# A change to a kernel

A Trainium2 kernel in raw Bass. Each change is traced through the code before it is run; then its result is given, and at the end why.

## The inputs

From the reference program:

~~~python
D_MODEL = 1024
BATCH = 1
SEQ = 512
DEPTH = 2
DEC_BATCH = 1
DEC_SEQ = 64
PAST_LEN = 128
CHUNK = 64
Q_BLOCK = 128
DSA_Q_BLOCK = 32
NORM_EPS = 1e-6
SUBLN_EPS = 1e-5
N_EVEN = (DEPTH + 1) // 2
N_ODD = DEPTH // 2
MLA_HEADS = 8
MLA_NOPE = 128
MLA_ROPE = 64
MLA_V = 128
Q_LORA = 384
KV_LORA = 256
ROPE_THETA = 10000.0
MLA_SCALE = (MLA_NOPE + MLA_ROPE) ** -0.5
DIFF_HEADS = 8
DIFF_DIM = 64
DIFF_SCALE = DIFF_DIM ** -0.5
DIFF_QK = DIFF_HEADS * 2 * DIFF_DIM
DSA_HEADS = 8
DSA_DIM = 128
DSA_W = DSA_HEADS * DSA_DIM
DSA_SCALE = DSA_DIM ** -0.5
IDX_HEADS = 8
IDX_DIM = 64
IDX_SCALE = IDX_DIM ** -0.5 * IDX_HEADS ** -0.5
DSA_TOPK = 256
NUM_BUCKETS = 32
MAX_DISTANCE = 128
REL_HEADS = 8
D_FF = -(-8 * D_MODEL // (3 * 256)) * 256
IN_EVEN = Q_LORA + KV_LORA + MLA_ROPE + 3 * DIFF_QK
SPLIT_EVEN = [Q_LORA, Q_LORA + KV_LORA, Q_LORA + KV_LORA + MLA_ROPE,
              Q_LORA + KV_LORA + MLA_ROPE + DIFF_QK, Q_LORA + KV_LORA + MLA_ROPE + 2 * DIFF_QK]
~~~

The reference program's inputs, by name, type and shape:

~~~text
x_prompt: float32 [1, 512, 1024]
x_sample: float32 [1, 64, 1024]
cache_mla_ckv: float32 [1, 1, 128, 256]
cache_mla_kpe: float32 [1, 1, 128, 64]
cache_diff_k: float32 [1, 1, 128, 8, 128]
cache_diff_v: float32 [1, 1, 128, 8, 128]
cache_dsa_k: float32 [1, 1, 128, 8, 128]
cache_dsa_v: float32 [1, 1, 128, 8, 128]
cache_dsa_kidx: float32 [1, 1, 128, 64]
g_attn_even: float32 [1, 1024]
w_in_even: float32 [1, 1024, 3776]
g_q_lora: float32 [1, 384]
w_q_up: float32 [1, 384, 1536]
g_kv_lora: float32 [1, 256]
w_kv_up: float32 [1, 256, 2048]
lambda_q1: float32 [1, 64]
lambda_k1: float32 [1, 64]
lambda_q2: float32 [1, 64]
lambda_k2: float32 [1, 64]
g_diff_subln: float32 [1, 128]
w_out_even: float32 [1, 2048, 1024]
g_attn_odd: float32 [1, 1024]
w_in_odd: float32 [1, 1024, 3656]
w_out_odd: float32 [1, 1024, 1024]
rel_bias_table: float32 [32, 8]
g_ffn: float32 [2, 1024]
w_gate: float32 [2, 1024, 2816]
w_up: float32 [2, 1024, 2816]
w_down: float32 [2, 2816, 1024]
g_final: float32 [1024]
~~~

## The kernel

This version passes the check below. Parts that the changes do not touch are left out, as marked.

~~~python
import math
from contextlib import ExitStack
import numpy as np
import concourse.bass as bass
from concourse import mybir
F32 = mybir.dt.float32
F32R = mybir.dt.float32r
BF16 = mybir.dt.bfloat16
ALU = mybir.AluOpType
ACT = mybir.ActivationFunctionType
P = 128
D = 1024
# ... lines 13 to 19 left out
QT = SEQ // P
TOK_TILES = QT + 1
NORM_EPS, SUBLN_EPS = 1e-6, 1e-5
HEADS = 8
# ... lines 24 to 31 left out
IDX_SCALE = IDX_DIM ** -0.5 * HEADS ** -0.5
LAM_INIT = 0.8 - 0.6 * math.exp(-0.3 * 0)
BUCKETS, MAX_DISTANCE = 32, 128
TOPK_PROMPT = min(256, SEQ // 4)
TOPK_SAMPLE = min(256, (PAST + DEC) // 4)
D_FF = 2816
FT = D_FF // P
PARTS = (12, 10)
# ... lines 40 to 46 stand in the diff
TAKEN = -3.0e38
BIAS_W = SEQ + DEC + PAST
REL = SEQ + P
class Order:
    def __init__(self):
        self.names = []
        self.index = {}
    def add(self, *name):
        self.index[name] = len(self.names)
        self.names.append(name)
    def at(self, *name):
        return self.index[name]
    def made(self, *name):
        return self.index[name] + 1
def kind_of(h):
    return ("mla", "diff", "dsa")[h // HEADS]
# ... lines 63 to 66 left out
def finished_pair(h):
    first = 0 if h < 16 else 16
    return h - 2 if h % 2 == 0 and h > first else None
def out_tile(h, s):
    first = 0 if h < 16 else 16
    p = h - 2 - h % 2
    if p < first:
        return None
    if kind_of(p) == "diff":
        return (p, s) if h % 2 else None
    if h % 2:
# ... lines 78 to 91 stand in the diff
    unit_cols, unit_end = {}, {}
    begins = []
    used_up = set()
    acc_pair, acc_prev, last_user = {}, {}, {}
    s_bank, s_prev = {}, {}
    def unit(*name, cols=UNIT, end=None, in_slot=False):
# ... lines 98 to 103 left out
    def group(*name, use=None):
        acc_pair[name] = use if use is not None else 1 - acc_pair.get(acc.names[-1] if acc.names else None, 1)
# ... lines 106 to 108 left out
    def scores(name, bank, last={}):
        sc.add(*name)
        s_bank[name] = bank
        s_prev[name] = last.get(bank)
        last[bank] = sc.made(*name)
    def plan_prologue(g):
        if kind_of(g) == "mla":
            unit("kv", g, cols=2 * KLT * P, end=("v", g))
            unit("pe", g, cols=2 * QLT * P, end=("ps", g))
            unit("q", g, cols=QLT * P, end=("q", g))
            for w in ("k", "v", "pe", "ps", "q"):
                group(w, g)
            jobs.add("k", g)
            jobs.add("q", g)
        else:
# ... lines 124 to 127 left out
            jobs.add("q", g)
            jobs.add("k", g)
            tr.add("kc", g)
            tr.add("k", g)
    def plan_burst(p):
        for half in range(2):
            unit("wo", p, half, end=("wo", p, 4 * half + 3))
        for m in range(DT):
            group("wo", p, m)
    def plan_attention(h):
# ... lines 138 to 142 left out
        for s in range(SLOTS):
            finished = []
            c = chunks(g)[s] if g is not None else None
# ... lines 146 to 151 left out
                tr.add("v", h)
                tr.add("v5", h)
                if h % 16:
                    group("pv", h - 1, use=SHORT)
            if s == 2:
# ... lines 157 to 162 stand in the diff
            if s == 7 and g is not None and kind_of(g) != "mla":
                tr.add("kc", g)
                tr.add("k", g)
            if c:
                what, k0, k1, total = c
                if k0 == 0 and what not in ("v", "ps") or (k0 == 0 and what == "v" and kind_of(g) != "mla"):
                    if kind_of(g) != "mla":
# ... lines 170 to 172 left out
                    elif what == "k":
                        unit("kv", g, cols=2 * KLT * P, end=("v", g), in_slot=True)
                    else:
                        unit("pe", g, cols=2 * QLT * P, end=("ps", g), in_slot=True)
                if k1 == total:
                    group(what, g, use=LONG)
                    if kind_of(g) != "mla":
# ... lines 180 to 187 stand in the diff
                    unit("wo", pair_out, m // 4, end=("wo", pair_out, m + 3), in_slot=True)
                if m % 4 == 3:
                    finished.append(("wo", pair_out, m // 4))
                group("wo", pair_out, m, use=SHORT)
            begins.append((("slot", h, s), len(units.names) - 1, set(used_up)))
# ... lines 193 to 195 left out
        if p is not None and kind_of(p) == "diff":
            jobs.add("o", p)
            jobs.add("o", p + 1)
    def plan_tail(h):
        if kind_of(h) == "diff":
            group("bs", h)
        jobs.add("o", h - 1)
        jobs.add("o", h)
# ... lines 204 to 240 left out
    for i in range(4):
        unit("qi", i, end=("qi", i))
        group("qi", i)
        jobs.add("qi", i)
    unit("ki", cols=DT * (IDX_DIM + HEADS), end=("ki",))
    group("ki")
    tr.add("kic")
    for t in range(TOK_TILES):
        tr.add("ki", t)
# ... lines 250 to 253 left out
    for t in IDX_TILES:
        for hh in range(HEADS):
# ... lines 256 to 264 left out
            tr.add("y", t, c)
    unit_dmas = {n: 1 for n in units.names}
    unit_dmas[("kp",)] = 3
    for n in units.names:
        if n[0] == "pe":
            unit_dmas[n] = 3 * QLT
# ... lines 271 to 279 stand in the diff
        run[slot] += 16 * unit_dmas[n]
        raw_value[n] = run[slot]
    splits, nxt = {}, AHEAD
    for place, last_begun, used in begins:
        splits[place] = []
        while (nxt < len(units.names) and nxt <= last_begun + AHEAD
               and (before_in_slot[units.names[nxt]] is None or before_in_slot[units.names[nxt]] in used)):
# ... lines 287 to 298 left out
    with ctx:
# ... lines 300 to 306 left out
        def sb(name, shape, dt=F32):
            off = cursor[0]
            cursor[0] += size(shape, dt)
            return at(name, shape, dt, off)
        def overlay(start, *specs):
            out = []
            for name, shape, dt in specs:
                out.append(at(name, shape, dt, start))
                start += size(shape, dt)
# ... lines 316 to 324 stand in the diff
        WH.append(wh)
        WL.append(wl)
        RSTD = sb("RSTD", [P, NT])
        sq_off = cursor[0]
        SQ, SACC = sb("SQ", [P, NT]), sb("SACC", [P, NT])
        IDN, ONES = sb("IDN", [P, P]), sb("ONES", [P, P])
        IDB = sb("IDB", [P, P], BF16)
        MROW, MONE = sb("MROW", [P, P], BF16), sb("MONE", [P, CHUNK], BF16)
        NG = 5 * DT + QLT + KLT + 1
        GV = sb("GV", [P, NG])
        GSUB = sb("GSUB", [P, 1])
        LAM = sb("LAM", [P, 4])
        NLAM = sb("NLAM", [P, 1])
        STAT = sb("STAT", [P, 2, 16])
        SEED = sb("SEED", [P, 1])
        shared = cursor[0]
        RSTDQ = sb("RSTDQ", [P, NT])
        arena = cursor[0]
        PTh, PTl = sb("PTh", [P, QT, SEQ], F32R), sb("PTl", [P, QT, SEQ], F32R)
        PSh, PSl = sb("PSh", [P, 2, DEC], F32R), sb("PSl", [P, 2, DEC], F32R)
        PR0 = sb("PR0", [P, 2, SEQ])
        SX0 = sb("SX0", [P, SEQ])
        mix_off = cursor[0]
        MIXh, MIXl = sb("MIXh", [P, 2, NT], F32R), sb("MIXl", [P, 2, NT], F32R)
        BO = sb("BO", [P, 2, NT])
        second = cursor[0]
        PR1 = sb("PR1", [P, 2, SEQ])
        SX1 = sb("SX1", [P, SEQ])
# ... lines 353 to 378 left out
        (SEL, WIDX, TOP8), end3 = overlay(
            extras2, ("SEL", [P, 3 * P + 2 * P + 4 * P + 192], BF16), ("WIDX", [P, TOK_TILES, HEADS], F32),
# ... lines 381 to 386 left out
        (GR, OH, VROW, TAB), e = overlay(
            extras2, ("GR", [NG, P], F32), ("OH", [BUCKETS, REL], F32), ("VROW", [HEADS, REL], F32),
            ("TAB", [BUCKETS, HEADS], F32))
# ... lines 390 to 394 left out
        (KIF, KIC, KIh, KIl), e = overlay(
            arena, ("KIF", [P, TOK_TILES, IDX_DIM + HEADS], F32), ("KIC", [P, P], F32),
# ... lines 397 to 405 left out
        assert max(end, end3, end6, end7) <= nc.sbuf_usable_end, (end, end3, end6, end7, nc.sbuf_usable_end)
        def pb(name, cols):
            return ctx.enter_context(nc.psum_tensor(name, [P, cols], F32))
        ACC = [pb("ACC0", 1024), pb("ACC1", 1024)]
        SS, TT = pb("S", 1024), pb("T", 1024)
# ... lines 411 to 417 stand in the diff
        s_done, s_free = sem("s_done"), sem("s_free")
        job_hi, job_lo = sem("job_hi"), sem("job_lo")
        pe_hi, pe_lo = sem("pe_hi"), sem("pe_lo")
        x_in = [sem(f"x_in{i}") for i in range(XPARTS)]
        id_in, c_in, b_in, lam_in, rope_in, cc_in = (sem(n) for n in ("id_in", "c_in", "b_in", "lam_in", "rope_in", "cc_in"))
        x_turned, x_taken, kp_done, kp_taken = (sem(n) for n in ("x_turned", "x_taken", "kp_done", "kp_taken"))
        qg_hi, v_st, v_ld = sem("qg_hi"), sem("v_st"), sem("v_ld")
        bias_in, kc_in, vc_in = [sem(f"bias_in{i}") for i in range(2)], sem("kc_in"), sem("vc_in")
        kf_out, vf_out, lat_out, kif_out, y_out = (sem(n) for n in ("kf_out", "vf_out", "lat_out", "kif_out", "y_out"))
        chain = sem("dve_chain")
        setup_c, setup_d = sem("setup_c"), sem("setup_d")
        xg_hi, xg_lo, sq_done, sacc = sem("xg_hi"), sem("xg_lo"), sem("sq_done"), sem("sacc")
        sum_done, sum_read, rt_done, rstd_done = (sem(n) for n in ("sum_done", "sum_read", "rt_done", "rstd_done"))
        lat_sq, qg_lo = sem("lat_sq"), sem("qg_lo")
        exp_done, sum_inverse, p_scaled, p_mixed = sem("exp_done"), sem("sum_inverse"), sem("p_scaled"), sem("p_mixed")
        pt_hi = sem("pt_hi")
        b_sq, rb_sqrt, o_norm, rope_sum = sem("b_sq"), sem("rb_sqrt"), sem("o_norm"), sem("rope_sum")
        sco_done, late_weighed, late_sco, sel_done = (sem(n) for n in ("sco_done", "late_weighed", "late_sco", "sel_done"))
        kidx_hi, kidx_lo = sem("kidx_hi"), sem("kidx_lo")
        sg_done, h_out, h_hi, h_lo = (sem(n) for n in ("sg_done", "h_out", "h_hi", "h_lo"))
        y_done, y_root, y_rstd = sem("y_done"), sem("y_root"), sem("y_rstd")
        y_taken = [sem(f"y_taken{c}") for c in range(2)]
        lam_dot, lam_exp, lat_ready, lat_root, rb_recip = (
            sem(n) for n in ("lam_dot", "lam_exp", "lat_ready", "lat_root", "rb_recip"))
# ... lines 442 to 479 left out
        def lo_count(u):
            return sum(not by_pool(n) for n in units.names[:u + 1])
# ... lines 482 to 496 left out
        def _(sp):
# ... lines 498 to 500 left out
            def unit_loads(name):
# ... lines 502 to 510 left out
                if w == "ki":
                    return [(0, IDX_DIM + HEADS, tiles(w_odd, 0, DT, ODD_IDX + HEADS * IDX_DIM, IDX_DIM + HEADS))]
                g = name[1]
                hh = g % HEADS
                if w in ("q", "k", "v") and kind_of(g) != "mla":
                    src, first = (w_even, EVEN_LAT) if kind_of(g) == "diff" else (w_odd, 0)
                    return [(0, P, tiles(src, 0, DT, first + "qkv".index(w) * HEADS * HD + hh * HD, HD))]
                if w == "q":
                    return [(0, P, tiles(a["w_q_up"][0], 0, QLT, hh * (HD + ROPE), HD))]
                if w == "kv":
                    return [(0, 2 * P, tiles(a["w_kv_up"][0], 0, KLT, hh * 2 * HD, 2 * HD))]
                if w == "wo":
                    src = a["w_out_even"][0] if g < 16 else a["w_out_odd"][0]
                    return [(0, 4 * P, tiles(src, (g % 16) * P, 2, name[2] * 4 * P, 4 * P))]
            def raw_view(name, off, n):
                v = RAW[slot_of[name]][:, 0:unit_cols[name]]
                per = {"kv": KLT, "wo": 2}.get(name[0], unit_cols[name] // P)
                if name[0] == "ki":
                    per = DT
                return v.rearrange("p (k m) -> p k m", k=per)[:, :, off:off + n]
            def load_unit(*name):
# ... lines 532 to 537 stand in the diff
                    for k in range(QLT):
                        rows = wq[k * P:(k + 1) * P, :].rearrange("p (h c) -> p h c", c=HD + ROPE)
                        pe = rows[:, name[1]:name[1] + 2, HD:HD + ROPE]
                        dst = raw[:, k * P:(k + 1) * P].rearrange("p (h c) -> p h c", h=2)
                        dsw = raw[:, (QLT + k) * P:(QLT + k + 1) * P].rearrange("p (h c) -> p h c", h=2)
                        sp.dma_start(dst, pe).then_inc(loaded, 16)
                        sp.dma_start(dsw[:, :, 0:half], pe[:, :, half:ROPE]).then_inc(loaded, 16)
                        sp.dma_start(dsw[:, :, half:ROPE], pe[:, :, 0:half]).then_inc(loaded, 16)
                    return
                for off, n, src in unit_loads(name):
                    sp.dma_start(raw_view(name, off, n), src).then_inc(loaded, 16)
            def load_x(i):
                c = slice(i * D // XPARTS, (i + 1) * D // XPARTS)
                sp.dma_start(XT[:, 0:QT, c], a["x_prompt"][0][:, c].rearrange("(t p) d -> p t d", p=P)).then_inc(x_in[i], 16)
                sp.dma_start(XT[0:DEC, QT, c], a["x_sample"][0][:, c]).then_inc(x_in[i], 16)
# ... lines 553 to 559 left out
            sp.dma_start(COS[:, :], a["cos"]).then_inc(rope_in, 16)
            sp.dma_start(SIN[:, :], a["sin"]).then_inc(rope_in, 16)
            sp.dma_start(CCK[:, 0:KV_LORA], a["cache_mla_ckv"][0, 0]).then_inc(cc_in, 16)
            for o in (0, ROPE):
                sp.dma_start(CCK[:, KV_LORA + o:KV_LORA + o + ROPE], a["cache_mla_kpe"][0, 0]).then_inc(cc_in, 16)
            sp.wait_ge(acc_free, acc.made("vrow"))
            sp.dma_start(scratch["vrow"], VROW[:, :]).then_inc(v_st, 16)
            for i in Q_LATS:
                load_unit("lat", i)
            sp.wait_ge(v_st, 16)
            sp.dma_start(scratch["bias"][:, :, 0:REL],
                         bass.AP(scratch["vrow"].tensor, 0, [[REL, HEADS], [0, P], [1, REL]])).then_inc(v_ld, 16)
# ... lines 572 to 578 left out
            def store_keys(g):
                sp.wait_ge(t_free, tr.made("v5", g))
                dst = ("diff_k", "dsa_k")[kind_of(g) == "dsa"]
                c = slice((g % HEADS) * HD, (g % HEADS + 1) * HD)
                sp.dma_start(outs[dst + "_prompt"][:, c].rearrange("(t p) d -> p t d", p=P), KF[:, 0:QT, :]).then_inc(kf_out, 16)
                sp.dma_start(outs[dst + "_sample"][:, c], KF[0:DEC, QT, :]).then_inc(kf_out, 16)
                dst = ("diff_v", "dsa_v")[kind_of(g) == "dsa"]
                sp.dma_start(outs[dst + "_prompt"][:, c].rearrange("(t p) d -> p t d", p=P), VF[:, 0:QT, :]).then_inc(vf_out, 16)
                sp.dma_start(outs[dst + "_sample"][:, c], VF[0:DEC, QT, :]).then_inc(vf_out, 16)
            def attention(h):
                g = None if last_of_layer(h) else h + 1
                for s in range(SLOTS):
                    if g is not None:
                        unit_begin(load_unit, g, chunks(g)[s])
                    if out_tile(h, s) and out_tile(h, s)[1] % 4 == 0:
                        load_unit("wo", out_tile(h, s)[0], out_tile(h, s)[1] // 4)
                if kind_of(h) != "mla" and g is not None:
                    store_keys(h)
            def ffn(layer):
                wg, wu, wd = a["w_gate"][layer], a["w_up"][layer], a["w_down"][layer]
                done = 0
                for part, n in enumerate(PARTS):
                    u0 = units.at("g", layer, part, 0)
                    vg = wg.rearrange("(k p) m -> p k m", p=P)
                    vu = wu.rearrange("(k p) m -> p k m", p=P)
                    if part == 0:
# ... lines 605 to 611 stand in the diff
                            ).then_inc(raw_in[slot_at(u0 + j)], 16)
                    u0 = units.at("d", layer, part, 0, 0)
                    with sp.Fori(0, DT // 2) as i:
                        for j in range(4):
# ... lines 616 to 622 stand in the diff
                            ).then_inc(raw_in[slot_at(u0 + j)], 16)
                    done += n
            prologue(0)
            for h in LAYER_HEADS[0]:
                attention(h)
            for half in range(2):
                load_unit("wo", 14, half)
# ... lines 630 to 633 left out
            load_unit("ki")
            sp.wait_ge(xg_lo, XFIN * 3)
            for o in (0, IDX_DIM):
                sp.dma_start(KIC[:, o:o + IDX_DIM], a["cache_dsa_kidx"][0, 0]).then_inc(cc_in, 16)
# ... lines 638 to 640 left out
            for half in range(2):
                load_unit("wo", 22, half)
            store_keys(23)
            ffn(1)
            for t in range(TOK_TILES):
                for taken in y_taken:
                    sp.wait_ge(taken, t + 1)
                dst = outs["y_prompt"][t * P:(t + 1) * P, :] if t < QT else outs["y_sample"]
                sp.dma_start(dst, YT[0:rows_of(t), t, :]).then_inc(y_out, 16)
            sp.wait_ge(lat_out, 16 * 4)
            sp.wait_ge(kf_out, 16 * 2 * 16)
            sp.wait_ge(vf_out, 16 * 2 * 16)
            sp.wait_ge(kif_out, 16 * 2)
            sp.wait_ge(y_out, 16 * TOK_TILES)
# ... lines 655 to 733 left out
        def _(pe):
# ... lines 735 to 763 left out
            def project_x(name, wname, k0, k1, norm, m=P, stride=P):
# ... lines 765 to 770 left out
                if k1 == DT:
                    ins.then_inc(acc_done, 1)
# ... lines 773 to 785 left out
            def squares_sum(name, lats, first):
                out = open_pair(name)
                for n, i in enumerate(lats):
                    pe.wait_ge(lat_sq, first + n + 1)
                    ins = ones_sum(out, SQL[:, i, :], n == 0, n == len(lats) - 1)
                ins.then_inc(acc_done, 1)
# ... lines 792 to 796 left out
            pe.transpose(out[0:P, 0:NG], GR[0:NG, :], IDN[0:NG, 0:NG]).then_inc(acc_done, 1)
# ... lines 798 to 801 left out
            pe.matmul(out[0:HEADS, SEQ:REL], TAB[:, :], OH[:, SEQ:REL], start=True, stop=True).then_inc(acc_done, 1)
            for i in KV_LATS:
                open_pair("lat", i)
            for m in range(DT):
# ... lines 806 to 808 left out
                for i in KV_LATS:
                    wh, wl = unit_ready("lat", i)
                    ins = k_tile(pair(acc.at("lat", i)), wh, wl, m * P, P, XGh[:, m, :], XGl[:, m, :], m == 0, m == DT - 1)
                    if m == DT - 1:
                        ins.then_inc(acc_done, 1)
# ... lines 814 to 831 left out
            def latents_to_tokens():
                pe.wait_ge(lat_ready, jobs.made("ckv", KLT - 1))
# ... lines 834 to 840 left out
            def latent_product(name, wname, first_col, stride, k0, k1, total, xh, xl, width):
# ... lines 842 to 845 left out
                if k1 == total:
                    ins.then_inc(acc_done, 1)
# ... lines 848 to 877 left out
            def head_scores(h, t):
                kind, r, w = kind_of(h), rows_of(t), keys_of(t)
                qh, ql = Qh[h % 2], Ql[h % 2]
                if t == 0:
                    pe.wait_ge(job_lo, max(jobs.made("q", h), jobs.made("k", h)))
# ... lines 883 to 887 left out
                if kind == "diff":
# ... lines 889 to 891 left out
                    for i, (left, right) in enumerate(((qh, Kh), (qh, Kl), (ql, Kh))):
                        for m in range(2):
                            rows, out = slice(DIFF_DIM * m, DIFF_DIM * (m + 1)), S[s_bank["s", h, t, m]]
                            ins = pe.matmul(out[0:r, 0:w], left[rows, qc], right[rows, kc], start=(i == 0), stop=(i == 2))
                            if i == 2:
                                ins.then_inc(s_done, 1)
# ... lines 898 to 901 left out
                else:
# ... lines 903 to 911 left out
                    if kind == "dsa" and t > 0:
                        first, n = sel_cols(t)
# ... lines 914 to 927 left out
                    ins.then_inc(s_done, 1)
# ... lines 929 to 939 left out
            def weighted_values(h):
                out = open_pair("pv", h)
                pe.wait_ge(t_free, tr.made("p", h, QT))
                pe.wait_ge(job_lo, jobs.made("v", h))
# ... lines 944 to 951 left out
                ins.then_inc(acc_done, 1)
            def subnorm_sum(h):
                out = open_pair("bs", h)
                pe.wait_ge(b_sq, h - 7)
                ones_sum(out, SQ).then_inc(acc_done, 1)
            def output_tile(p, m):
                out = open_pair("wo", p, m)
                wh, wl = unit_ready("wo", p, m // 4)
                if m == 0:
                    pe.wait_ge(job_lo, jobs.made("o", p + 1))
                for k in range(2):
                    ins = k_tile(out, wh, wl, k * 4 * P + (m % 4) * P, P, MIXh[:, k, :], MIXl[:, k, :], k == 0, k == 1)
                ins.then_inc(acc_done, 1)
# ... lines 965 to 986 left out
            def ffn(layer):
                norm = 2 * layer + 1
                for part, n in enumerate(PARTS):
                    u0, a0 = units.at("g", layer, part, 0), acc.at("g", layer, part, 0)
                    def gate_or_up(i, j, first=False):
                        out = pair(a0 + j)
                        pe.wait_ge(w_lo, lo_count(u0 + j) + 4 * i)
# ... lines 994 to 999 left out
                        ins.then_inc(acc_done, 1)
# ... lines 1001 to 1008 left out
                    u0, a0, k_half = units.at("d", layer, part, 0, 0), acc.at("d", layer, part, 0), n // 2
                    h0 = hidden_made(layer, part) - n
                    with pe.Fori(0, DT // 2) as i:
                        for j in range(2):
                            out = pair(a0 + j)
                            pe.wait_ge(acc_free, a0 + j - 1 + 2 * i)
                            for half in range(2):
                                u = u0 + 2 * j + half
                                pe.wait_ge(h_lo, FREE + h0 + (half + 1) * k_half)
                                pe.wait_ge(w_lo, lo_count(u) + 4 * i)
# ... lines 1019 to 1022 left out
                                ins.then_inc((w_used, acc_done)[half], 1)
# ... lines 1024 to 1031 left out
            def prologue(g):
                if kind_of(g) == "mla":
                    latents_to_tokens()
                    pe.wait_ge(job_lo, jobs.made("ckv", KLT - 1))
# ... lines 1036 to 1058 left out
            pe.wait_ge(acc_free, acc.made("ki"))
# ... lines 1060 to 1063 left out
            pe.wait_ge(job_lo, jobs.made("qi", 3))
# ... lines 1065 to 1067 left out
            for t in IDX_TILES:
                r, w = rows_of(t), keys_of(t)
                spans = [(0, w, 0)] if t < QT else [(0, PAST, NT), (PAST, w, SEQ)]
                for pair_of in range(HEADS // 2):
                    for m in range(2):
                        pe.wait_ge(s_free, s_prev["i", t, 2 * pair_of + m])
                    for c0, c1, k0 in spans:
                        kc = slice(k0, k0 + c1 - c0)
                        for part, (left, right) in enumerate(((QIh, KIh), (QIh, KIl), (QIl, KIh))):
                            for m in range(2):
# ... lines 1078 to 1080 left out
                                if part == 2 and c1 == w:
                                    ins.then_inc(s_done, 1)
# ... lines 1083 to 1104 left out
            ins.then_inc(acc_done, 1)
# ... lines 1106 to 1109 left out
        def _(act):
            def unit_hi(name):
                n = unit_cols[name]
                slot = slot_of[name]
                act.wait_ge(raw_in[slot], raw_value[name])
# ... lines 1115 to 1117 left out
                act.activation(WH[slot][:, 0:n], RAW[slot][:, 0:n], ACT.Copy).then_inc(w_hi, 1)
# ... lines 1119 to 1121 left out
            def rotated_hi(g):
                act.wait_ge(rope_sum, g // 2 + 1)
                if g:
                    act.wait_ge(s_done, last_s(g - 1))
# ... lines 1126 to 1128 left out
            def job(*name):
                src, hi, _ = job_of(name)
                act.wait_ge(*job_source(name))
                if name[0] == "v" and kind_of(name[1]) != "mla":
                    act.wait_ge(vc_in, 16 * (name[1] - 7))
                room = job_room(name)
                if room:
                    act.wait_ge(*room)
                if name == ("o", 0):
                    act.wait_ge(lat_out, 16 * 4)
                act.activation(hi, src, ACT.Copy).then_inc(job_hi, 1)
# ... lines 1140 to 1202 left out
            def cached_keys_hi(g):
                act.wait_ge(t_done, tr.made("kc", g))
                if g:
                    act.wait_ge(s_done, last_s(g - 1))
                act.activation(Kh[:, NT:NK], T[tr.at("kc", g) % 2][:, 0:P], ACT.Copy).then_inc(pt_hi, 1)
            def exponents(h, t):
# ... lines 1209 to 1214 left out
                for m in range(maps(h)):
                    act.wait_ge(s_free, sc.made("s", h, t, m))
# ... lines 1217 to 1223 left out
            def turned_hi(h, t):
                out = T[tr.at("p", h, t) % 2]
                act.wait_ge(t_done, tr.made("p", h, t))
                if h:
                    act.wait_ge(acc_done, acc.made("pv", h - 1))
# ... lines 1229 to 1234 left out
            def b_square(h):
                act.wait_ge(acc_free, acc.made("pv", h))
                if h > 8:
                    act.wait_ge(acc_done, acc.made("bs", h - 1))
# ... lines 1239 to 1242 left out
            def attention(h):
                g, p = None if last_of_layer(h) else h + 1, finished_pair(h)
                for s in range(SLOTS):
                    c = chunks(g)[s] if g is not None else None
# ... lines 1247 to 1249 left out
                        exponents(h, s)
                        scale_probs(h, s)
                    if s == 2:
                        if h % 16 and kind_of(h - 1) == "diff":
                            b_square(h - 1)
# ... lines 1255 to 1266 stand in the diff
                    b_root(p)
                    job("o", p)
                    job("o", p + 1)
            def tail(h, norm):
                if kind_of(h) == "diff":
                    b_square(h)
                    b_root(h - 1)
                job("o", h - 1)
                job("o", h)
                begin("wo", h - 1, 0)
                for m in range(DT):
                    if m == 4:
                        begin("wo", h - 1, 1)
                    x_tile(m, norm, GOFF[norm], (acc_free, acc.made("wo", h - 1, m)))
            def ffn(layer):
                norm = 2 * layer + 2
                root(2 * layer + 1)
                for part, n in enumerate(PARTS):
                    u0, d0 = units.at("g", layer, part, 0), units.at("d", layer, part, 0, 0)
                    a0, da = acc.at("g", layer, part, 0), acc.at("d", layer, part, 0)
                    h0 = hidden_made(layer, part) - n
                    if part:
                        act.wait_ge(acc_done, acc.made("d", layer, 0, DT - 1))
                    with act.Fori(0, n // 2) as i:
                        for j in range(4):
                            u = u0 + j + AHEAD
                            slot = slot_at(u)
                            act.wait_ge(raw_in[slot], raw_value[units.names[u]] + 16 * i)
                            act.wait_ge(acc_done, a0 + j + 4 * i)
                            act.activation(WH[slot][:, :], RAW[slot][:, :], ACT.Copy).then_inc(w_hi, 1)
# ... lines 1297 to 1304 left out
                    def down(i, is_last=False):
                        for j in range(4):
# ... lines 1307 to 1309 left out
                            else:
                                slot = slot_at(u)
                                act.wait_ge(raw_in[slot], raw_value[units.names[u]] + 16 * i)
                                if j % 2 == 0:
                                    act.wait_ge(acc_done, da + j // 2 + 2 * i)
# ... lines 1315 to 1317 left out
                                act.activation(WH[slot][:, 0:c], RAW[slot][:, 0:c], ACT.Copy).then_inc(w_hi, 1)
# ... lines 1319 to 1343 left out
            act.wait_ge(acc_free, acc.made("ki"))
# ... lines 1345 to 1348 left out
            act.wait_ge(t_free, tr.made("ki", QT))
# ... lines 1350 to 1352 left out
            for t in IDX_TILES:
                for hh in range(HEADS):
                    r, w = rows_of(t), keys_of(t)
                    act.wait_ge(s_done, sc.made("i", t, hh))
# ... lines 1357 to 1363 left out
                    if t in LATE_TILES:
                        if late == 0:
                            act.wait_ge(sco_done, len(EARLY_TILES) * HEADS)
                        if late >= 2:
                            act.wait_ge(late_sco, late - 1 + (t == QT))
                        act.wait_ge(s_free, sc.made("i", t, hh))
# ... lines 1370 to 1390 left out
        def _(dve):
# ... lines 1392 to 1396 left out
            def unit_lo(name):
# ... lines 1398 to 1403 left out
                dve.tensor_tensor(WL[slot][:, 0:n], RAW[slot][:, 0:n], WH[slot][:, 0:n].bitcast(F32),
                                  ALU.subtract).then_inc(w_lo, 1)
# ... lines 1406 to 1408 left out
            def evacuate(name, write):
                dve.wait_ge(acc_done, acc.made(*name))
# ... lines 1411 to 1432 left out
            def latent_mean(name, width, dst):
                dve.wait_ge(acc_done, acc.made(name))
# ... lines 1435 to 1443 left out
            dve.wait_ge(acc_done, acc.made("gv"))
# ... lines 1445 to 1449 left out
            dve.wait_ge(acc_done, acc.made("vrow"))
            dve.tensor_scalar(VROW[:, :], pair(acc.at("vrow"))[0:HEADS, 0:REL], 1.0 / DIFF_SCALE, None, ALU.mult).then_inc(acc_free, 1)
# ... lines 1452 to 1508 left out
            def write_projection(g, what):
                kind = kind_of(g)
                out = pair(acc.at(what, g))
                dve.wait_ge(acc_done, acc.made(what, g))
                if what == "pe":
                    dve.wait_ge(job_lo, jobs.made("q", g) if g else jobs.made("kpe"))
                if what == "ps":
                    dve.wait_ge(job_lo, jobs.made("k", g))
# ... lines 1517 to 1559 left out
            def take_values(h):
                dve.wait_ge(t_done, tr.made("v", h))
                if h:
                    dve.wait_ge(job_lo, jobs.made("v", h - 1))
# ... lines 1564 to 1573 left out
            def row_maxima(h, t):
# ... lines 1575 to 1579 left out
                for m in range(maps(h)):
                    name = ("s", h, t, m)
                    src = S[s_bank[name]]
                    dve.wait_ge(s_done, sc.made(*name))
# ... lines 1584 to 1616 left out
            def take_output(h):
                dve.wait_ge(acc_done, acc.made("pv", h))
                if h % 16 >= 2:
                    dve.wait_ge(job_lo, jobs.made("o", h - 2))
                dve.tensor_copy(BO[:, h % 2, :], pair(acc.at("pv", h))[:, 0:NT]).then_inc(acc_free, 1)
            def b_mean(h):
                dve.wait_ge(acc_done, acc.made("bs", h))
# ... lines 1624 to 1636 left out
            def select_rounds(tiles, k0, k1):
# ... lines 1638 to 1641 left out
                if k0 == 0 and tiles == LATE_TILES:
                    dve.wait_ge(late_sco, len(LATE_TILES) * HEADS + 1)
# ... lines 1644 to 1652 left out
            def write_selection(tiles):
                for t in tiles:
                    first, n = sel_cols(t)
# ... lines 1656 to 1693 left out
                        evacuate(("wo", *out_tile(h, s)), add_to_x(out_tile(h, s)[1]))
# ... lines 1695 to 1710 left out
            def ffn(layer):
                norm = 2 * layer + 2
                rstd(2 * layer + 1)
                for part, n in enumerate(PARTS):
                    u0, d0 = units.at("g", layer, part, 0), units.at("d", layer, part, 0, 0)
                    a0, da = acc.at("g", layer, part, 0), acc.at("d", layer, part, 0)
                    h0 = hidden_made(layer, part) - n
                    with dve.Fori(0, n // 2) as i:
                        for j in range(4):
# ... lines 1720 to 1722 left out
                            dve.tensor_tensor(WL[slot][:, :], RAW[slot][:, :], WH[slot][:, :].bitcast(F32),
                                              ALU.subtract).then_inc(w_lo, 1)
                            dve.wait_ge(acc_done, a0 + j + 1 + 4 * i)
# ... lines 1726 to 1731 left out
                    def down(i, is_last=False):
                        for j in range(4):
# ... lines 1734 to 1736 left out
                            else:
# ... lines 1738 to 1740 left out
                                dve.tensor_tensor(WL[slot][:, 0:c], RAW[slot][:, 0:c], WH[slot][:, 0:c].bitcast(F32),
                                                  ALU.subtract).then_inc(w_lo, 1)
                            if j % 2:
# ... lines 1744 to 1746 left out
                                dve.wait_ge(acc_done, da + q + 1 + 2 * i)
# ... lines 1748 to 1763 left out
            def prologue(g):
# ... lines 1765 to 1774 left out
                dve.wait_ge(job_lo, jobs.made("kpe"))
# ... lines 1776 to 1785 left out
            for i in range(4):
                begin("qi", i)
                if i >= 2:
                    dve.wait_ge(job_lo, jobs.made("qi", i - 2))
# ... lines 1790 to 1792 left out
            dve.wait_ge(acc_done, acc.made("ki"))
            dve.tensor_tensor(YK[0:n, 0:NT].rearrange("p (b c) -> p b c", b=2), halves(pair(acc.at("ki")))[0:n],
                              two(RSTD[0:n, :]), ALU.mult).then_inc(acc_free, 1)
# ... lines 1796 to 1802 left out
            for t in range(TOK_TILES):
                r = rows_of(t)
                dve.wait_ge(t_done, tr.made("ki", t))
                dve.tensor_copy(KIF[0:r, t, :], T[tr.at("ki", t) % 2][0:r, 0:n]).then_inc(t_free, 1)
            dve.wait_ge(t_free, tr.made("ki", QT))
# ... lines 1808 to 1810 left out
            for t in EARLY_TILES:
                r, score = rows_of(t), score_of(t)
                for hh in range(HEADS):
                    dve.wait_ge(s_free, sc.made("i", t, hh))
# ... lines 1815 to 1841 left out
            dve.wait_ge(acc_done, acc.made("sum", 4))
# ... lines 1843 to 1855 left out
        def _(pool):
# ... lines 1857 to 1863 left out
            def job(*name):
                src, hi, lo = job_of(name)
                pool.wait_ge(job_hi, jobs.made(*name))
                pool.tensor_tensor(lo, src, hi.bitcast(F32), ALU.subtract).then_inc(job_lo, 1)
# ... lines 1868 to 1896 left out
            def load_bias(h):
                if h in (8, 9):
                    pool.wait_ge(s_done, last_s(7))
# ... lines 1900 to 1902 left out
                for rows, c0, n, at_0 in ((P, 0, SEQ, P - 1), (DEC, SEQ, DEC, SEQ - 1), (DEC, SEQ + DEC, PAST, 3 * P - 1)):
                    src = bass.AP(scratch["bias"].tensor, (h % HEADS) * P * BIAS_W + at_0, [[BIAS_W - 1, rows], [1, n]])
                    pool.dma_start(MH[h % 2][0:rows, c0:c0 + n], src).then_inc(bias_in[h % 2], 16)
            def load_cached_keys(g):
                if g > 8:
                    pool.wait_ge(t_done, tr.made("kc", g - 1))
                else:
                    pool.wait_ge(s_done, last_s(g - 1))
                src = a["cache_diff_k"] if kind_of(g) == "diff" else a["cache_dsa_k"]
                pool.dma_start(KC[:, :], src[0, 0, :, g % HEADS, :]).then_inc(kc_in, 16)
            def load_cached_values(g):
                pool.wait_ge(job_lo, jobs.made("v", g - 1))
                src = a["cache_diff_v"] if kind_of(g) == "diff" else a["cache_dsa_v"]
                pool.dma_start(VF[:, TOK_TILES, :], src[0, 0, :, g % HEADS, :]).then_inc(vc_in, 16)
            def rope(g):
                pool.wait_ge(acc_free, acc.made("ps", g))
                pool.tensor_tensor(rotated(g), rotated(g), YK[:, 0:NT], ALU.add).then_inc(rope_sum, 1)
            def attention(h):
                g, p = None if last_of_layer(h) else h + 1, finished_pair(h)
                for s in range(SLOTS):
                    c = chunks(g)[s] if g is not None else None
                    if s == 2:
# ... lines 1925 to 1930 stand in the diff
                    if s == 6:
                        if h == 7:
                            load_cached_keys(8)
                        if g is not None and kind_of(g) != "mla":
                            load_cached_values(g)
                        if h == 7:
                            load_bias(8)
# ... lines 1938 to 1945 stand in the diff
                if p is not None and kind_of(p) == "diff":
                    job("o", p)
                    job("o", p + 1)
            def tail(h, norm):
                job("o", h - 1)
                job("o", h)
                begin("wo", h - 1, 0)
                begin("wo", h - 1, 1)
# ... lines 1954 to 1970 left out
            begin("kv", 0)
            job("k", 0)
# ... lines 1973 to 2061 left out
~~~

## The check

Each version is built for the chip and then run in the instruction-level simulator with its race detector on. The run must end, and the outputs must be finite and agree with the reference within bounds. A version can fail by a data race, a semaphore race, a deadlock, NaN or inf, wrong values, a read of memory that it has not written, or a refusal by the build. The simulator fills memory that was never written with NaN and refuses most reads of bytes that still belong to an earlier tile.

## Change 1, to the kernel above

~~~diff
--- before.py
+++ after.py
@@ -40,7 +40,7 @@
 EVEN_LAT = Q_LORA + KV_LORA + ROPE
 ODD_IDX = 3 * HEADS * HD
 UNIT = 8 * P
-SLOTS_ATTENTION, SLOTS_FFN = 3, 4
+SLOTS_SHARED, SLOTS_ALL = 3, 4
 AHEAD = 2
 XPARTS = 4
 BIG = -1.0e30
@@ -78,14 +78,15 @@
         return (p, s + DT // 2) if s < DT // 2 else None
     return (p, s - DT // 2) if s >= DT // 2 else None
 CHUNKS = {
-    "mla": [("q", 0, 1), ("q", 1, 2), ("q", 2, 3), ("k", 0, 1), ("k", 1, 2), ("pe", 0, 3), ("ps", 0, 3), ("v", 0, 2)],
+    "even": [("q", 0, 1), ("q", 1, 2), ("q", 2, 3), ("k", 0, 1), ("k", 1, 2), ("pe", 0, 3), ("ps", 0, 3), ("v", 0, 2)],
+    "odd": [("q", 0, 1), ("q", 1, 2), ("q", 2, 3), ("k", 0, 1), ("k", 1, 2), ("v", 0, 2), None, None],
     "full": [("q", 0, 3), ("q", 3, 6), ("q", 6, 8), ("k", 0, 3), ("k", 3, 6), ("k", 6, 8), ("v", 0, 4), ("v", 4, 8)],
 }
 SLOTS = 8
 def chunks(g):
     if kind_of(g) == "mla":
         total = {"q": QLT, "k": KLT, "v": KLT, "pe": QLT, "ps": QLT}
-        return [None if c[0] in ("pe", "ps") and g % 2 else (*c, total[c[0]]) for c in CHUNKS["mla"]]
+        return [c and (*c, total[c[0]]) for c in CHUNKS["odd" if g % 2 else "even"]]
     return [(*c, DT) for c in CHUNKS["full"]]
 def build(nc, a, outs, scratch):
     units, acc, tr, sc, jobs = Order(), Order(), Order(), Order(), Order()
@@ -157,6 +158,9 @@
                 if p is not None and kind_of(p) != "diff":
                     jobs.add("o", p)
                     jobs.add("o", p + 1)
+            if s == 3 and g is not None:
+                jobs.add("q", g)
+            if s == 4:
                 jobs.add("v", h)
             if s == 3 and h % 16 and kind_of(h - 1) == "diff":
                 group("bs", h - 1, use=SHORT)
@@ -180,8 +184,8 @@
                         finished.append((what, g))
                     elif what in ("q", "v", "ps"):
                         finished.append(({"v": "kv", "ps": "pe"}.get(what, what), g))
-                    if what in ("q", "k"):
-                        jobs.add(what, g)
+                    if what == "k":
+                        jobs.add("k", g)
             if out_tile(h, s):
                 pair_out, m = out_tile(h, s)
                 if m % 4 == 0:
@@ -271,9 +275,14 @@
         if n[0] == "kv":
             unit_dmas[n] = 1
     slot_of, before_in_slot, raw_value = {}, {}, {}
-    held, run = [None] * SLOTS_FFN, [0] * SLOTS_FFN
+    held, run = [None] * SLOTS_ALL, [0] * SLOTS_ALL
+    def any_slot(n):
+        if n[0] in ("q", "k", "v", "wo"):
+            first = 6 if n[0] == "wo" else 8
+            return first <= n[1] and n != ("wo", 14, 1) and n not in (("q", 16), ("k", 16), ("v", 16))
+        return n[0] in ("g", "u", "d")
     for n in units.names:
-        free = range(SLOTS_FFN if n[0] in "gud" else SLOTS_ATTENTION)
+        free = range(SLOTS_ALL if any_slot(n) else SLOTS_SHARED)
         slot = min(free, key=lambda x: -1 if held[x] is None else units.at(*held[x]))
         slot_of[n], before_in_slot[n] = slot, held[slot]
         held[slot] = n
@@ -316,9 +325,9 @@
             return out, start
         X = sb("X", [P, DT, NT])
         XGh, XGl = sb("XGh", [P, DT, NT], F32R), sb("XGl", [P, DT, NT], F32R)
-        RAW = [sb(f"RAW{i}", [P, UNIT]) for i in range(SLOTS_ATTENTION)]
-        WH = [sb(f"WH{i}", [P, UNIT], F32R) for i in range(SLOTS_ATTENTION)]
-        WL = [sb(f"WL{i}", [P, UNIT], F32R) for i in range(SLOTS_ATTENTION)]
+        RAW = [sb(f"RAW{i}", [P, UNIT]) for i in range(SLOTS_SHARED)]
+        WH = [sb(f"WH{i}", [P, UNIT], F32R) for i in range(SLOTS_SHARED)]
+        WL = [sb(f"WL{i}", [P, UNIT], F32R) for i in range(SLOTS_SHARED)]
         own = nc.sbuf_usable_end // 32 * 32 - 3 * size([P, UNIT], F32)
         (raw, wh, wl), e = overlay(own, ("RAW3", [P, UNIT], F32), ("WH3", [P, UNIT], F32R), ("WL3", [P, UNIT], F32R))
         RAW.append(raw)
@@ -411,7 +420,7 @@
         S, T = [SS[:, 0:512], SS[:, 512:1024]], [TT[:, 0:512], TT[:, 512:1024]]
         def sem(name):
             return ctx.enter_context(nc.semaphore(name))
-        raw_in = [sem(f"raw_in{i}") for i in range(SLOTS_FFN)]
+        raw_in = [sem(f"raw_in{i}") for i in range(SLOTS_ALL)]
         w_hi, w_lo, w_lo_pool, w_used = sem("w_hi"), sem("w_lo"), sem("w_lo_pool"), sem("w_used")
         acc_done, acc_free = sem("acc_done"), sem("acc_free")
         t_done, t_free = sem("t_done"), sem("t_free")
@@ -532,6 +541,11 @@
                 raw, loaded = RAW[slot_of[name]], raw_in[slot_of[name]]
                 if before_in_slot[name]:
                     sp.wait_ge(*lo_made(before_in_slot[name]))
+                if slot_of[name] == SLOTS_SHARED:
+                    if name[1] <= HEADS:
+                        sp.wait_ge(acc_done, acc.made("v", HEADS - 1))
+                    if 16 <= name[1] <= 18:
+                        sp.wait_ge(s_done, sc.made("i", QT, HEADS - 1))
                 if name[0] == "pe":
                     wq = a["w_q_up"][0]
                     half = ROPE // 2
@@ -605,7 +619,7 @@
                         sp.wait_ge(*lo_made(units.names[u0 - 1]))
                     with sp.Fori(0, n // 2) as i:
                         for j in range(4):
-                            sp.wait_ge(w_lo, lo_count(u0 + j) - SLOTS_FFN + 4 * i)
+                            sp.wait_ge(w_lo, lo_count(u0 + j) - SLOTS_ALL + 4 * i)
                             sp.dma_start(
                                 RAW[slot_at(u0 + j)][:, :].rearrange("p (k m) -> p k m", k=DT),
                                 (vg, vu)[j % 2][:, :, bass.ds(2 * P * i + (done + j // 2) * P, P)],
@@ -616,7 +630,7 @@
                             k = n // 2
                             r0 = (done + (j % 2) * k) * P
                             vd = wd[r0:r0 + k * P, :].rearrange("(k p) m -> p k m", p=P)
-                            sp.wait_ge(w_lo, lo_count(u0 + j) - SLOTS_FFN + 4 * i)
+                            sp.wait_ge(w_lo, lo_count(u0 + j) - SLOTS_ALL + 4 * i)
                             sp.dma_start(
                                 RAW[slot_at(u0 + j)][:, 0:k * P].rearrange("p (k m) -> p k m", k=k),
                                 vd[:, :, bass.ds(2 * P * i + (j // 2) * P, P)],
@@ -1255,12 +1269,15 @@
                         if p is not None and kind_of(p) != "diff":
                             job("o", p)
                             job("o", p + 1)
+                    if s == 3 and g is not None:
+                        job("q", g)
+                    if s == 4:
                         job("v", h)
                     if s == 7 and g is not None and kind_of(g) != "mla":
                         cached_keys_hi(g)
                     begin("slot", h, s)
-                    if c and c[2] == c[3] and c[0] in ("q", "k"):
-                        job(c[0], g)
+                    if c and c[2] == c[3] and c[0] == "k":
+                        job("k", g)
                     if c and c[0] == "ps":
                         rotated_hi(g)
                 if p is not None and kind_of(p) == "diff":
@@ -1925,6 +1942,9 @@
                         if p is not None and kind_of(p) != "diff":
                             job("o", p)
                             job("o", p + 1)
+                    if s == 3 and g is not None:
+                        job("q", g)
+                    if s == 4:
                         job("v", h)
                         if g is not None and kind_of(h) != "mla":
                             load_cached_keys(g)
@@ -1938,8 +1958,8 @@
                             load_bias(9)
                         if kind_of(h) != "mla" and h + 2 < len(ALL_HEADS):
                             load_bias(h + 2)
-                    if c and c[2] == c[3] and c[0] in ("q", "k"):
-                        job(c[0], g)
+                    if c and c[2] == c[3] and c[0] == "k":
+                        job("k", g)
                     if c and c[0] == "ps":
                         rope(g)
                     begin("slot", h, s)
~~~

### Trace

1. The hunks in order.
 - SLOTS names become SHARED=3 and ALL=4.
 - CHUNKS gets "even" and "odd". For odd MLA heads, v moves from slot 7 to slot 5, and slots 6 and 7 are None.
 - Plan: job q(g) at the start of slot 3, job v(h) at slot 4, job k where it was.
 - `any_slot` lets q/k/v of heads from 8 and wo from 6 use ring slot 3 (RAW3, WH3, WL3), except wo(14,1) and q/k/v 16.
 - Names in the buffers, `raw_in`, and the SP loops.
 - `load_unit` gets two waits for slot 3: `acc_done` of ("v", 7), and `s_done` of ("i", QT, 7).
 - ACT and Pool: job order as in the plan. Pool's `load_cached_keys(g)` goes along to slot 4.

2. Job order. Plan, slot 2: o jobs; slot 3: q(g); slot 4: v(h), then k(g) after the chunk (MLA k ends in slot 4, full k in slot 5). ACT: slot 3 `job("q", g)`, slot 4 `job("v", h)`, then after `begin` `job("k", g)`. Pool: q, v, k. With g None, q is absent in all three. The order agrees, and every wait takes its number from `jobs.made`.

3. Does a consumer need q or v earlier? `head_scores(g, 0)` needs q and k in the next head. `weighted_values(h)` needs v(h), and, unless h is the last head of its layer, its group is planned in head h+1. DVE's "pe" write in slot 5 waits for q of slot 3. `take_values(h)` waits for v(h-1), from the previous head. `load_cached_values(g)` in Pool's slot 6 waits for v(h) of slot 4. Each consumer comes later than its job.

4. KC: Pool loads it in slot 4, after `t_done` of kc(g-1); the transpose kc(g) is planned at slot 7. It is later than before but still ahead of its use.

5. v(g) at slot 5 for odd g. It opens the LONG pair after k(g) of slot 4, as pe does for even heads. The destination buffer of the v write is in left-out lines (1517 to 1559), so nothing is claimed of it.

6. Names in `any_slot`: "kv", "pe", "lat", "qi", "ki" and "kp" fall to the last return and give False. `name[1]` is read only for slot 3, so ("ki",) never reaches it. A unit of 1024 columns fits UNIT.

7. Slots by hand around q8. Units in attention(5), g=6: q6, wo(2,1), kv6, pe6. Attention(6), g=7: q7 (slot 0), kv7 (slot 3), wo(4,0) (slot 4, since `out_tile(6,4)` = (4,0)). Attention(7), g=8: q8, wo(4,1), k8, v8. Before q8 only slots 0 to 2 rotate: q6 a, wo(2,1) b, kv6 c, pe6 a, q7 b, kv7 c, wo(4,0) a. q8 is the first that may use slot 3, where `held[3]` is None with key -1. So q8 gets slot 3 and `before_in_slot[q8]` is None.

8. When are these units split? The loop admits `nxt <= last_begun + AHEAD` with the former holder None or used. At place ("slot", 6, 0), last_begun is q7. kv7 (former kv6, used up by v6 in slot 7 of attention(5)) and wo(4,0) (former pe6, used up by ps6 in slot 6) are admitted. At ("slot", 6, 3), last_begun is kv7; index(q8) = index(kv7) + 2, and its former holder is None. So q8 falls into the split list of ("slot", 6, 3). Before the change its former holder was q7, finished in slot 2, so the place was the same, but the load had no wait on v7.

9. The load of q8 now. SP issues wo(4,0), then in attention(7) calls `load_unit("q", 8)`, which meets `sp.wait_ge(acc_done, acc.made("v", HEADS - 1))`. v7 is the group planned in attention(6) slot 5. So raw_in[3] stays 0 until PE finishes v7.

10. ACT in attention(6), slot 3: `begin("slot", h, s)` runs `unit_hi(q8)`, with `act.wait_ge(raw_in[slot], raw_value[name])` = 16. ACT stops there, before its slot 4 work: exponents(6,4), job v(6), job k(7).

11. Can PE reach the end of v7 meanwhile? acc_done counts groups in order: k7, wo(4,0), v7. v7 takes the LONG pair that k7 held, so it needs the `acc_free` that DVE gives when it writes k7, in slot 4. DVE's own splitting of q8 belongs to slot 3 as well: `unit_lo` subtracts `WH[slot]`, which ACT must write first (the wait itself is in left-out lines). If q8 is DVE's unit, DVE stands before k7's evacuation. The ring is: SP waits for v7, v7 for acc_free of k7, DVE for w_hi of q8, ACT for raw_in of q8, and that for SP.

12. If `by_pool(q8)` holds instead (that line is left out), Pool stands and DVE may go on. ACT still stands before exponents(6,4) and turned_hi of the late tiles. PE's transposes of the probabilities and the T banks need those; their place relative to the v7 chunk is not printed. A stop is likely there too, but not closed.

13. Would moving v from slot 7 to slot 5 have cured this? The split place is slot 3, still two slots before v7, so it would not.

14. The odd-layer wait. q17 follows v16, and its former holder in slot 3 is an FFN d unit, so it may be split as early as the place where k16 is begun. Whether that place stands before ACT's index tiles is left out. A similar ring is possible, but later.

15. FFN slots. Through layer 0 the ring runs q8:3, wo(4,1), k8, v8, q9:3 and so on, up to wo(12,0) in a shared slot, wo(12,1):3, wo(14,0) and wo(14,1) shared. The first g takes wo(12,0)'s slot, and from there the four rotate. `slot_at(u0 + j)` stays fixed across trips, and the raw step of 16 per trip holds. The SP wait on the last earlier unit covers the first trip. This part is sound.

16. Memory of RAW3 at the top of SBUF: the overlays it may meet are in left-out lines. The two new waits are on PE, and what PE had waited for from other engines is partly in left-out lines, so a race against other engines cannot be ruled out from the printed lines.

17. Weighing. The ring of steps 8 to 11 is met in head 6 on every schedule, provided that the split lists are as the printed loop gives them and q8's low part is DVE's. It precedes every possible race in the odd layer. The forecast is a hang, with the remaining doubt in the unseen `by_pool` and the body of the split loop.

Verdict before the run: it deadlocks (chance of passing: 30 in 100).

### Result

The version deadlocked.

~~~text
DeadlockException: Deadlock detected!
simulate(): machine quiescent with 17 timeline(s) still parked — deadlock:
  core 0 I-11051: parked on SemWait { wait: SyncWait { sync_type: semaphore, id: 103, ant_name: Some("raw_in3"), wait_mode: sem_ge_imm, wait_value: Some(16), wait_reg: None }, receive_overhead_ns: 8 }
  core 0 I-13704: parked on SemWait { wait: SyncWait { sync_type: semaphore, id: 161, ant_name: Some("pt_hi"), wait_mode: sem_ge_imm, wait_value: Some(34), wait_reg: None }, receive_overhead_ns: 7 }
  core 0 I-16276: parked on SemWait { wait: SyncWait { sync_type: semaphore, id: 104, ant_name: Some("w_hi"), wait_mode: sem_ge_imm, wait_value: Some(32), wait_reg: None }, receive_overhead_ns: 35 }
[cut]
~~~

## Trying a fix

Steps 8 to 10 found it: `raw_in3` at 16 is slot 3's first load, q8's, which waits for v7. `pt_hi` 34 and `w_hi` 32 likely wait behind ACT; the rest is cut. If slot 3's first unit is split after slot 5 of attention(6), its wait on v7 closes no ring: k8 is, at ("slot", 7, 0).

~~~diff
--- before.py
+++ after.py
@@ -280,5 +280,5 @@
         if n[0] in ("q", "k", "v", "wo"):
             first = 6 if n[0] == "wo" else 8
-            return first <= n[1] and n != ("wo", 14, 1) and n not in (("q", 16), ("k", 16), ("v", 16))
+            return first <= n[1] and n not in (("q", 8), ("wo", 14, 1), ("q", 16), ("k", 16), ("v", 16))
         return n[0] in ("g", "u", "d")
     for n in units.names:
~~~

q8 takes q7's slot, free at ("slot", 6, 3), and wo(4,1) takes kv7's, free at ("slot", 6, 6). k8 opens slot 3 after v7 has been issued. The rotation shifts: wo(14,1) would now meet slot 3, its exclusion acts, and the first g takes slot 3, as before the change. q17's wait on the index scores and the overlays under RAW3 rest on left-out lines and remain the risk. Chance of passing: 82 in 100.

The patched version passed the check.

The run bears out that q8 in slot 3, with its wait on v7, made the hang; on a chip the patched version was not run. It cures the fault and adds no wait. It gives up one part of the change: q8 shares q7's slot, so its load again waits for q7's split. The rotation also shifts and was not tested alone. The forecast's doubt about q17 and the overlays rested on left-out lines; the check met no fault there.

## Why change 1 failed

On an in-order engine a split may not be planned ahead of work on which the event that its load awaits depends. The rule comes from the code: the split loop looks only at `last_begun + AHEAD` and the former holder, so a wait written into `load_unit` is unknown to it. Before the change attention kept to three slots and `load_unit` had no wait on v7. A chip would hang as well: these semaphore waits are in the program, and the Trainium skill's "Debugging Trainium Hangs" lists unsatisfiable waits as a cause (not run).

The trace in hindsight. Steps 7 to 10 decided it, and recounted they hold, as does the rotation of step 15 for the failing text. Step 11 rested on the unseen `by_pool`. The instruction ids appear to follow the order of the engine blocks, so the waiter on `pt_hi` is likely DVE and the one on `w_hi` likely Pool. That is step 12's branch, with DVE likely held by the missing turned tile and not by `unit_lo`, so the proviso in step 17 was likely unnecessary. Step 14's second ring rests on left-out lines and was not reached by the failing version. The patched version still puts q17 in slot 3 after an FFN d unit, with the same wait, and did not stop there. Step 16's doubt about the overlays stays open for the failing text; in the patched version, where k8 is the first to use RAW3, the race detector found nothing.

To carry over. When a load gets an extra wait, for example because its buffer joins a rotation late, check where the planner's look-ahead puts the consumer of that load. Otherwise an in-order engine may be told to consume the load before the work that releases it.
